# A change to a kernel

A Trainium2 kernel in raw Bass. Each change is traced through the code before it is run; then its result is given, and at the end why.

## The inputs

From the reference program:

~~~python
D_MODEL = 1024
BATCH = 1
SEQ = 1024
DEPTH = 2
DEC_BATCH = 1
DEC_SEQ = 32
PAST_LEN = 512
CHUNK = 64
QBLK = 128
PLE_DIM = 256
ROPE_THETA = 500000.0
EPS = 1e-6
NEG_INF = -1e30
A_HEADS = 8
A_DH = 64
A_WIDTH = A_HEADS * 2 * A_DH
A_ROT = A_DH // 4
B_HEADS = 16
B_DH = 64
B_WIDTH = B_HEADS * B_DH
N_A = (DEPTH + 1) // 2
N_B = DEPTH // 2
kernel_name = 'hybrid_diffattn_stickbreak_stream_step'
_drawn_inputs = setup_inputs
def setup_inputs(seed: int = 0) -> dict:
    key = jax.random.key(seed)
    ks = jax.random.split(key, 24)
    f32 = jnp.float32
    def nrm(k, shape, scale=1.0):
        return jax.random.normal(k, shape, f32) * scale
    return {
        'x_prompt': nrm(ks[0], (BATCH, SEQ, D_MODEL)),
        'x_sample': nrm(ks[1], (DEC_BATCH, DEC_SEQ, D_MODEL)),
        'cache_a_k': nrm(ks[2], (N_A, DEC_BATCH, PAST_LEN, A_HEADS, 2, A_DH)),
        'cache_a_v': nrm(ks[3], (N_A, DEC_BATCH, PAST_LEN, A_HEADS, 2 * A_DH)),
        'cache_b_k': nrm(ks[4], (N_B, DEC_BATCH, PAST_LEN, B_HEADS, B_DH)),
        'cache_b_v': nrm(ks[5], (N_B, DEC_BATCH, PAST_LEN, B_HEADS, B_DH)),
        'p_prompt': nrm(ks[6], (DEPTH, BATCH, SEQ, PLE_DIM)),
        'p_sample': nrm(ks[7], (DEPTH, DEC_BATCH, DEC_SEQ, PLE_DIM)),
        'a_norm_g': 1.0 + nrm(ks[8], (N_A, D_MODEL), 0.02),
        'a_w_in': nrm(ks[9], (N_A, D_MODEL, 4 * A_WIDTH), D_MODEL ** -0.5),
        'a_lam_q1': nrm(ks[10], (N_A, A_DH), 0.1),
        'a_lam_k1': nrm(ks[11], (N_A, A_DH), 0.1),
        'a_lam_q2': nrm(ks[12], (N_A, A_DH), 0.1),
        'a_lam_k2': nrm(ks[13], (N_A, A_DH), 0.1),
        'a_subln_g': 1.0 + nrm(ks[14], (N_A, 2 * A_DH), 0.02),
        'a_w_out': nrm(ks[15], (N_A, A_WIDTH, D_MODEL), A_WIDTH ** -0.5),
        'b_norm_g': 1.0 + nrm(ks[16], (N_B, D_MODEL), 0.02),
        'b_w_in': nrm(ks[17], (N_B, D_MODEL, 4 * B_WIDTH), D_MODEL ** -0.5),
        'b_w_out': nrm(ks[18], (N_B, B_WIDTH, D_MODEL), B_WIDTH ** -0.5),
        'ple_w_proj': nrm(ks[19], (DEPTH, PLE_DIM, D_MODEL), PLE_DIM ** -0.5),
        'ple_w_gate': nrm(ks[20], (DEPTH, D_MODEL, D_MODEL), D_MODEL ** -0.5),
        'final_norm_g': 1.0 + nrm(ks[21], (D_MODEL,), 0.02),
    }
def setup_inputs(seed=0):
    import zlib
    import numpy as np
    out = dict(_drawn_inputs(seed))
    spreads = {}
    factors = {'a_norm_g': 2.985,
     'a_lam_q1': 8.0,
     'a_subln_g': 7.198,
     'b_norm_g': 8.066,
     'final_norm_g': 7.545,
     'cache_a_v': 2.882,
     'cache_b_k': 2.742,
     'a_lam_q2': 3.006}
    for name, (base, spread) in spreads.items():
        noise = np.random.default_rng([zlib.crc32(name.encode()), seed]).standard_normal(out[name].shape)
        drawn = base * np.exp(spread * noise) if base else spread * noise
        out[name] = __import__('jax').numpy.asarray(drawn.astype(out[name].dtype))
    for name, factor in factors.items():
        out[name] = (out[name] * factor).astype(out[name].dtype)
    return out
~~~

## The kernel

This version passes the check below. Parts that the changes do not touch are left out, as marked.

~~~python
import math
from contextlib import ExitStack
import numpy as np
import concourse.bass as bass
from concourse import mybir
F32 = mybir.dt.float32
F32R = mybir.dt.float32r
ACT = mybir.ActivationFunctionType
ALU = mybir.AluOpType
AX = mybir.AxisListType
P = 128
D = 1024
KT = D // P
SEQ, DEC, PAST = 1024, 32, 512
ROWS = SEQ + DEC
NT = SEQ // P
PADDED = SEQ + P
GROUPS = D // P
DH = 64
STAGES = 4
PB = PAST // P
PLE = 256
PT = PLE // P
CHUNK = 64
# ... lines 25 to 31 stand in the diff
CREDIT = 1
class Count:
    def __init__(self, per, r):
        self.per, self.r, self.seen = per, r, {}
    def nth(self, x, k):
        return self.r * self.per[x] + k + CREDIT
    def before(self, x):
        return self.nth(x, 0)
    def all(self, x):
        return self.nth(x, self.per[x])
    def next(self, x):
        self.seen[x] = self.seen.get(x, 0) + 1
        return self.nth(x, self.seen[x])
# ... lines 45 to 55 left out
def three(pe, out, a, b, start, stop, **kw):
    pairs = [(a[0], b[0]), (a[1], b[0]), (a[0], b[1])]
    for n, (x, y) in enumerate(pairs):
        last = pe.matmul(out, x, y, start=start and n == 0, stop=stop and n == 2, **kw)
    return last
def norm_phase(nc, top, name, x_in, gain, ident, h, y_out=None):
    with ExitStack() as ctx:
        sb = lambda n, s, dt=F32: ctx.enter_context(nc.sbuf_tensor(f"{name}_{n}", s, dt))
# ... lines 64 to 67 left out
        rstd = sb("rstd", [P, 2])
        gb = sb("gb", [P, D])
        ps = ctx.enter_context(nc.psum_tensor(f"{name}_ps", [P, 2, KT, P], F32))
        per = {"gain": 16, "x_even": 16, "x_odd": 16, "sum": 2, "mean": 2, "log": 2, "rstd": 2, "h": 2,
            "turned": 2, "high": 2, "low": 2, "stored_even": 16, "stored_odd": 16, "fill": 1}
        S = semaphores(nc, ctx, name, per)
        loaded, stored = ("x_even", "x_odd"), ("stored_even", "stored_odd")
# ... lines 75 to 133 left out
        if y_out is None:
            @block.tensor
            def _(pe):
                def tile(at, t, u, n):
                    pe.wait_ge(S["h"], at.nth("h", u + 1))
                    pe.wait_ge(S["low"], at.nth("low", u - 1))
                    for k in range(KT):
                        last = pe.transpose(ps[:, u, k, 0:n], hn[0:n, u, k * P:(k + 1) * P], ident[0:n, 0:n])
                    last.then_inc(S["turned"], 1)
                rounds(pe, tile)
def attention_layer(nc, top, name, h, w_in, k_past, v_past, k_out, v_out, o_dram, consts, core):
    ident = consts["ident"]
    with ExitStack() as ctx:
        sb = lambda n, s, dt=F32: ctx.enter_context(nc.sbuf_tensor(f"{name}_{n}", s, dt))
        pb = lambda n, s: ctx.enter_context(nc.psum_tensor(f"{name}_{n}", s, F32))
        w = [sb("w_high", [P, KT, QC], F32R), sb("w_low", [P, KT, QC], F32R)]
        stage = sb("stage", [P, STAGES, QC])
        tok = sb("tok", [P, NT + 1, 3 * P])
        qk = [sb("qk_high", [P, 2, PADDED], F32R), sb("qk_low", [P, 2, PADDED], F32R)]
        kp = sb("kp", [P, PB, P])
# ... lines 154 to 166 stand in the diff
        table.update(core.TABLE)
        S = semaphores(nc, ctx, name, table)
        rows_ready = core.ROWS
        B = dict(tok=tok, qk=qk, kpt=kpt, vp=vp, gate=gate, gtmp=gtmp, o=o, pj=pj, acc=acc, sc=sc,
                 ident=ident, **core.memory(sb))
# ... lines 172 to 226 left out
        def _(act):
# ... lines 228 to 231 left out
            def body(r, more):
                at = Count(table, r)
                act.wait_ge(S["tok_stored"], at.before("tok_stored"))
                act.wait_ge(S["pv"], at.before("pv"))
                def turned_high(n):
                    act.wait_ge(S["turned"], at.next("turned"))
                    if n <= NT:
                        t, m = TILES[n]
                        out, src = qk[0][:, :, t * P:t * P + m], two[:, :, 0:m]
# ... lines 241 to 268 stand in the diff
            start_credits(dve, S)
            dve.memset(qk[0][:, :, ROWS:].bitcast(F32), 0.0)
            dve.memset(qk[1][:, :, ROWS:].bitcast(F32), 0.0)
            for q in range(DEC, P, DEC):
                dve.memset(tok[q:q + DEC, NT, :], 0.0)
            core.prepare(dve, B)
# ... lines 275 to 277 left out
            def body(r, more):
                at = Count(table, r)
                def turned_low(n):
                    dve.wait_ge(S["turned_high"], at.next("turned_high"))
                    if n <= NT:
                        t, m = TILES[n]
                        cols = slice(t * P, t * P + m)
                        out, sub, src = qk[1][:, :, cols], qk[0][:, :, cols], two[:, :, 0:m]
# ... lines 286 to 326 stand in the diff
            pe.wait_ge(S["fill"], 1 + 1)
            def body(r, more):
                at = Count(table, r)
                pe.wait_ge(S["w_low"], at.all("w_low"))
                pe.wait_ge(S[core.PJ_LEFT], at.before(core.PJ_LEFT))
                def project(t, n):
                    pe.wait_ge(S["tok_ready"], at.nth("tok_ready", t - 1))
                    rows = slice(t * P, t * P + n)
                    for k in range(KT):
                        last = three(pe, pj[0:n, t % 2, 0:3 * P], [x[:, k, rows] for x in h],
                                     [x[:, k, 0:3 * P] for x in w], k == 0, k == KT - 1)
                    last.then_inc(S["pj_tok"], 1)
                def turn(n):
                    if n == 0:
                        pe.wait_ge(S["o_ready"], at.before("o_ready"))
                    pe.wait_ge(S["turned_low"], at.nth("turned_low", n))
                    if n <= NT:
                        pe.wait_ge(S[rows_ready], at.nth(rows_ready, n + 1))
                        t, m = TILES[n]
                        if m < P:
                            pe.sem_inc(S["pe_tick"], 1)
                        for a in range(2):
                            last = pe.transpose(acc[:, a * P:a * P + m], tok[0:m, t, a * P:(a + 1) * P],
                                                ident[0:m, 0:m])
                    else:
                        pe.wait_ge(S["past"], at.nth("past", 32))
                        for b in range(PB):
                            last = pe.transpose(acc[:, b * P:(b + 1) * P], kp[:, b, :], ident[:, :])
                    last.then_inc(S["turned"], 1)
                for t, n in TILES:
# ... lines 357 to 384 stand in the diff
        return dict(p=[[sb(f"p{u}{c}", [P, SEQ]) for c in range(2)] for u in range(2)],
                    wt=sb("wt", [P, NT, QC]), mean=sb("mean", [P, P]), eps=sb("eps", [P, 1]),
                    mx=sb("mx", [P, 2, 2]), nm=sb("nm", [P, 2, 2]), sums=sb("sums", [P, 2, 2]),
                    ra=sb("ra", [P, 2, 4, 16]))
    def prepare(self, dve, B):
        dve.memset(B["mean"][:, :], 1.0 / P)
        dve.memset(B["eps"][:, :], EPS)
    def groups_of(self, u):
# ... lines 393 to 399 stand in the diff
            pool.wait_ge(S["rope"], at.nth("rope", t))
            x = tok[0:n, t, 0:2 * P].rearrange("p (c d) -> p c d", d=DH)
            xc, xs = ra[0:n, 0], ra[0:n, 1]
            pool.tensor_tensor(xc, x[:, :, 0:16], self.cos[0:n, t], ALU.mult)
            pool.tensor_tensor(xs, x[:, :, 0:16], self.sin[0:n, t], ALU.mult).then_inc(S["pool_link"], 1)
# ... lines 405 to 411 stand in the diff
            q0, n, nk = self.UNITS[u]
            if u:
                pe.wait_ge(S["probs"], at.nth("probs", 2 * u + c - 1))
            else:
                pe.wait_ge(S["probs"], at.before("probs"))
# ... lines 417 to 422 left out
            for rhs, k, kn in keys:
                last = three(pe, sc[0:n, 2 * c + k // 512, k % 512:k % 512 + kn],
                             [x[f, 0, q0:q0 + n] for x in B["qk"]], rhs, True, True)
            last.then_inc(S["scores"], 1)
        def turn_weights(u):
            q0, n, nk = self.UNITS[u]
            pe.wait_ge(S["weights"], at.nth("weights", u + 1))
            for k0, nb, rows in self.groups_of(u):
# ... lines 431 to 435 left out
                for b in range(nb):
                    k = (k0 + b) * P
                    last = pe.transpose(bank[:, b, :], p[u % 2][0][0:n, k:k + rows], B["ident"][0:n, 0:n])
                last.then_inc(S["w_turned"], 1)
                ring[0] += 1
        def values(c):
            c0, cn = CHUNKS[c]
# ... lines 443 to 447 left out
            if c == 2:
                for b in range(PB):
                    pe.matmul(acc[:, 0:cn], B["vp"][:, b, :], wt[:, b, 0:cn], start=b == 0, stop=False)
                last = pe.matmul(acc[:, 0:cn], B["tok"][0:DEC, NT, 2 * P:], wt[0:DEC, PB, 0:cn],
                                 start=False, stop=True)
            else:
                blocks = 4 * (c + 1)
                for b in range(blocks):
                    q = max(0, b * P - c0)
                    last = pe.matmul(acc[:, q:], B["tok"][:, b, 2 * P:], wt[:, b, q:],
                                     start=b == 0, stop=b == blocks - 1)
            last.then_inc(S["pv"], 1)
        def variance(c):
# ... lines 461 to 470 stand in the diff
            if u >= 1:
# ... lines 472 to 485 stand in the diff
            if u >= 2:
                act.wait_ge(S["w_turned"], at.nth("w_turned", sum(len(self.groups_of(x)) for x in range(u - 1))))
            act.wait_ge(S["neg_max"], at.next("neg_max"))
            act.activation(p[u % 2][c][0:n, 0:nk],
                                  sc[0:n, 2 * c:2 * c + 2, :].rearrange("p a n -> p (a n)")[:, 0:nk],
                                  ACT.Exp, bias=B["nm"][0:n, u % 2, c:c + 1],
                                  accum_out=B["sums"][0:n, u % 2, c:c + 1]).then_inc(S["probs"], 1)
        def move(u):
            q0, n, nk = self.UNITS[u]
            if u in (4, 8):
                act.wait_ge(S["pv"], at.nth("pv", u // 4))
            off = q0 % QC
            for k0, nb, rows in self.groups_of(u):
                act.wait_ge(S["w_turned"], at.next("w_turned"))
                bank = B["pj"][0:rows, ring[0] % 2, 0:nb * n].rearrange("p (b n) -> p b n", n=n)
                act.activation(wt[0:rows, k0:k0 + nb, off:off + n], bank, ACT.Copy).then_inc(S["moved"], 1)
                ring[0] += 1
# ... lines 503 to 510 stand in the diff
            act.activation(r, B["pj"][:, 2, 0:cn], ACT.Ln, bias=B["eps"][:, 0:1]).then_inc(S["log"], 1)
            act.wait_ge(S["log"], at.next("log"))
            act.activation(r, r, ACT.Exp, scale=-0.5).then_inc(S["rstd"], 1)
# ... lines 514 to 528 stand in the diff
            dve.wait_ge(S["scores"], at.next("scores"))
            s = sc[0:n, 2 * c:2 * c + 2, :].rearrange("p a n -> p (a n)")[:, 0:nk]
            if u < NT:
                dve.memset(s[0:CHUNK, nk - CHUNK:nk], NEG).then_inc(S["dve_link"], 1)
                dve.wait_ge(S["dve_link"], at.next("dve_link"))
            dve.reduce_max(mx[0:n, u % 2, c:c + 1], s, AX.X).then_inc(S["dve_link"], 1)
            dve.wait_ge(S["dve_link"], at.next("dve_link"))
            dve.tensor_scalar(nm[0:n, u % 2, c:c + 1], mx[0:n, u % 2, c:c + 1], -1.0, None, ALU.mult).then_inc(S["neg_max"], 1)
        def combine(u):
            q0, n, nk = self.UNITS[u]
            dve.wait_ge(S["probs"], at.next("probs"))
            dve.wait_ge(S["probs"], at.next("probs"))
            s, a, b = sums[0:n, u % 2], p[u % 2][0][0:n, 0:nk], p[u % 2][1][0:n, 0:nk]
            dve.reciprocal(s, s).then_inc(S["dve_link"], 1)
            dve.wait_ge(S["dve_link"], at.next("dve_link"))
            dve.tensor_scalar(s[:, 1:2], s[:, 1:2], self.neg_lam[0:n, 0:1], None, ALU.mult).then_inc(S["dve_link"], 1)
            dve.wait_ge(S["dve_link"], at.next("dve_link"))
            dve.tensor_scalar(b, b, s[:, 1:2], None, ALU.mult).then_inc(S["dve_link"], 1)
            dve.wait_ge(S["dve_link"], at.next("dve_link"))
            dve.scalar_tensor_tensor(out=a, in0=a, scalar=s[:, 0:1], in1=b, op0=ALU.mult, op1=ALU.add).then_inc(S["weights"], 1)
        def finish(c):
            c0, cn = CHUNKS[c]
            out = B["o"][:, c0:c0 + cn]
            dve.wait_ge(S["rstd"], at.next("rstd"))
            dve.tensor_tensor(out, B["acc"][:, 0:cn], out, ALU.mult).then_inc(S["dve_link"], 1)
# ... lines 554 to 567 stand in the diff
class StickBreaking:
# ... lines 569 to 579 stand in the diff
        return dict(m=[sb(f"m{i}", [P, QC]) for i in range(3)], s=[sb(f"s{i}", [P, QC]) for i in range(4)],
                    a=[sb(f"a{i}", [P, QC]) for i in range(4)], r=sb("r", [P, 2, 2, QC]),
                    rs=sb("rs", [P, 2, PB, DEC]), hide=sb("hide", [P, P], F32R),
# ... lines 583 to 590 left out
    def views(self, s, B):
        if self.UNITS[s][0] == 2:
            first = s % self.SLOTS
            assert first + 1 < self.SLOTS
            wide = lambda x: x[:, 0:2 * self.SN].rearrange("p (h n) -> p h n", h=2)
            return B["sc"][:, first:first + 2, 0:self.SN], wide(B["m"][s % 3]), wide(B["s"][s % 4]), wide(B["a"][s % 4])
        q, n, _ = self.span(s)
        return tuple(x[:, q:q + n] for x in (B["sc"][:, s % self.SLOTS, :], B["m"][s % 3], B["s"][s % 4], B["a"][s % 4]))
    def last_of(self, c):
# ... lines 600 to 606 stand in the diff
            c, b, hd = self.UNITS[s]
            slot = sc[:, s % self.SLOTS, :]
# ... lines 609 to 612 left out
            if c == 2:
                for b in range(self.SB):
                    for hd in range(2):
                        f = slice(hd * DH, (hd + 1) * DH)
                        keys = [x[f, b * P:(b + 1) * P] for x in B["kpt"]] if b < PB else [x[f, 1, SEQ:] for x in qk]
                        last = three(pe, self.views(s, B)[0][:, hd, b * DEC:(b + 1) * DEC], keys,
                                     [x[f, 0, SEQ:ROWS] for x in qk], b == 0, True, skip_group_check=True)
            else:
                q, n, _ = self.span(s)
                f = slice(hd * DH, (hd + 1) * DH)
                c0 = c * QC
                last = three(pe, slot[:, q:], [x[f, 1, b * P:(b + 1) * P] for x in qk],
                             [x[f, 0, c0 + q:c0 + QC] for x in qk], True, True, skip_group_check=True)
            last.then_inc(S["z"], 1)
        def after(s):
            c, b, hd = self.UNITS[s]
            slot, _, sp, _ = self.views(s, B)
            add = dict(start=False, stop=True, skip_group_check=True)
# ... lines 631 to 645 left out
        def values(s):
# ... lines 647 to 654 left out
            if c == 2:
                for b in range(self.SB):
                    for hd in range(2):
# ... lines 658 to 660 left out
                        last = pe.matmul(acc[f, 0:DEC], v, a[:, col:col + DEC], start=b == 0,
                                         stop=b == PB, skip_group_check=True)
            else:
                q = self.span(s)[0]
                f = slice(hd * DH, (hd + 1) * DH)
                last = pe.matmul(acc[f, q:], B["tok"][:, b, 2 * P + hd * DH:2 * P + (hd + 1) * DH], a[:, q:],
                                 start=b == 4 * c + 3, stop=b == 0, skip_group_check=True)
            if s == self.last_of(c):
                last.then_inc(S["pv"], 1)
        for s in range(self.N + 3):
            if s < self.N:
                scores(s)
            if 2 <= s < self.N + 2:
# ... lines 674 to 680 stand in the diff
                act.wait_ge(S["clamped"], at.next("clamped"))
                act.activation(m, m, ACT.Exp).then_inc(S["exp"], 1)
                act.wait_ge(S["exp"], at.next("exp"))
                act.activation(m, m, ACT.Ln, bias=1.0).then_inc(S["log"], 1)
            if s >= 2:
                j = s - 2
# ... lines 687 to 696 stand in the diff
            dve.memset(B["r"][:, c, :, :], 0.0).then_inc(S["r_zero"], 1)
        def softplus(s):
# ... lines 699 to 711 left out
                dve.tensor_tensor(sp[:, 0:P], sp[:, 0:P], strict[:, :], ALU.mult).then_inc(S["soft"], 1)
            else:
# ... lines 714 to 716 left out
                dve.tensor_tensor(new, new, strict_sample[:, :, :], ALU.mult).then_inc(S["dve_link"], 1)
                dve.wait_ge(S["dve_link"], at.next("dve_link"))
                rs = B["rs"]
                dve.tensor_copy(rs[:, :, PB - 1, :], new).then_inc(S["dve_link"], 1)
                dve.wait_ge(S["dve_link"], at.next("dve_link"))
                for b in reversed(range(PB - 1)):
                    ins = dve.tensor_tensor(rs[:, :, b, :], rs[:, :, b + 1, :], sp[:, :, (b + 1) * DEC:(b + 2) * DEC],
                                            ALU.add)
                    if b:
                        ins.then_inc(S["dve_link"], 1)
                        dve.wait_ge(S["dve_link"], at.next("dve_link"))
                    else:
                        ins.then_inc(S["soft"], 1)
        def finish(c):
            c0, cn = CHUNKS[c]
            dve.wait_ge(S["pv"], at.next("pv"))
            dve.wait_ge(S[f"o_stored{c}"], at.before(f"o_stored{c}"))
            dve.tensor_tensor(B["o"][:, c0:c0 + cn], B["acc"][:, 0:cn], B["gate"][:, c0:c0 + cn], ALU.mult).then_inc(S["o_ready"], 1)
        for s in range(self.N + 4):
            if s < self.N:
                slot, m, _, _ = self.views(s, B)
                dve.wait_ge(S["z"], at.next("z"))
                if s >= 3:
                    dve.wait_ge(S["soft"], at.nth("soft", s - 2))
                else:
                    dve.wait_ge(S["soft"], at.before("soft"))
                dve.tensor_scalar(m, slot, SOFT_MAX, None, ALU.min).then_inc(S["clamped"], 1)
            if 1 <= s <= self.N:
                softplus(s - 1)
# ... lines 746 to 754 stand in the diff
                q = self.span(s)[0]
                pool.wait_ge(S["soft"], at.nth("soft", s + 1))
# ... lines 757 to 762 stand in the diff
        pb = lambda n, s: ctx.enter_context(nc.psum_tensor(f"{name}_{n}", s, F32))
        NW = 2 * KT + PT
        w = [sb("w_high", [P, NW, D], F32R), sb("w_low", [P, NW, D], F32R)]
        stage = sb("stage", [P, 2, D])
        xt, x1, xo, sig = sb("xt", [P, D]), sb("x1", [P, D]), sb("xo", [P, D]), sb("sig", [P, D])
        pt = sb("pt", [P, PLE])
        ot = sb("ot", [P, KT, P])
        os_ = [sb("o_high", [P, KT, P], F32R), sb("o_low", [P, KT, P], F32R)]
        xs = [sb("x_high", [P, KT, P], F32R), sb("x_low", [P, KT, P], F32R)]
        ps_ = [sb("p_high", [P, PT, P], F32R), sb("p_low", [P, PT, P], F32R)]
        y, xtr, gt, pp = (pb(n, [P, 2, 512]) for n in ("y", "xtr", "gt", "pp"))
# ... lines 774 to 781 stand in the diff
            tile(0, P)
            with eng.Fori(1, NT) as t:
                tile(t, P)
            tile(NT, DEC)
        def done(x, t):
            return (t + 1) * per[x] + CREDIT
# ... lines 788 to 808 left out
        def _(act):
            act.preload_act_table_set("natural_log_exp_and_others")
            act.wait_ge(S["fill"], 1 + 1)
            def o_high(t, n):
# ... lines 813 to 835 stand in the diff
            o_high(0, P)
            for k in range(NW):
                act.wait_ge(S["w_odd" if k % 2 else "w_even"], 16 * (k // 2 + 1) + 1)
                act.activation(w[0][:, k, :], stage[:, k % 2, :], ACT.Copy).then_inc(S["w_high"], 1)
            tile(0, P, first=True)
            with act.Fori(1, NT - 1) as t:
# ... lines 842 to 848 stand in the diff
        def _(dve):
            start_credits(dve, S)
            dve.drain().then_inc(S["fill"], 1)
            def o_low(t, n):
                dve.wait_ge(S["o_high"], done("o_high", t))
                dve.tensor_tensor(os_[1][:, :, 0:n], ot[:, :, 0:n], os_[0][:, :, 0:n].bitcast(F32),
                                  ALU.subtract).then_inc(S["o_low"], 1)
            def residual(t, n):
                dve.wait_ge(S["y"], done("y", t))
                dve.wait_ge(S["x_loaded"], done("x_loaded", t))
                dve.wait_ge(S["copied"], done("copied", t - 1))
# ... lines 860 to 891 stand in the diff
                dve.tensor_tensor(w[1][:, k, :], stage[:, k % 2, :], w[0][:, k, :].bitcast(F32),
                                  ALU.subtract).then_inc(S["w_low"], 1)
            tile(0, P, first=True)
# ... lines 895 to 900 left out
        def _(pe):
            def product(out, n, parts, first_block, blocks):
                for half in range(2):
                    for k in range(blocks):
                        last = three(pe, out[0:n, half, :], [x[:, k, 0:n] for x in parts],
                                     [x[:, first_block + k, half * 512:(half + 1) * 512] for x in w],
                                     k == 0, k == blocks - 1)
# ... lines 908 to 914 stand in the diff
                pe.wait_ge(S["x_out"], done("x_out", t - 1))
                product(pp, n, ps_, 2 * KT, PT)
                product(gt, n, xs, KT, KT).then_inc(S["mixed"], 1)
            def turn(t, n):
                pe.wait_ge(S["x1"], done("x1", t))
                pe.wait_ge(S["p_loaded"], done("p_loaded", t))
                for k in range(KT):
                    pe.transpose(xtr[:, k // 4, k % 4 * P:k % 4 * P + n], x1[0:n, k * P:(k + 1) * P], ident[0:n, 0:n])
                for k in range(PT):
                    last = pe.transpose(y[:, 0, k * P:k * P + n], pt[0:n, k * P:(k + 1) * P], ident[0:n, 0:n])
                last.then_inc(S["turned"], 1)
# ... lines 926 to 937 left out
def head_constants(nc, top, lams, sub_gain, neg_lam, gain):
    lam_init = 0.8 - 0.6 * math.exp(-0.3 * 0)
    with ExitStack() as ctx:
        sb = lambda n, s: ctx.enter_context(nc.sbuf_tensor(f"lam_{n}", s, F32))
        rows, prod, dots = sb("rows", [P, 4, DH]), sb("prod", [P, 2, DH]), sb("dots", [P, 2])
        loaded, step, es = (top.enter_context(nc.semaphore(f"lam_{n}")) for n in ("loaded", "step", "exp"))
# ... lines 944 to 963 left out
def load_constants(nc, top, name, pairs):
    with ExitStack() as ctx:
        loaded = top.enter_context(nc.semaphore(f"{name}_loaded"))
# ... lines 967 to 972 left out
def build(nc, A, out):
    y, ak, av, bk, bv = out
    top = ExitStack()
    with top:
# ... lines 977 to 979 left out
        ident = top.enter_context(nc.sbuf_tensor("ident", [P, P], F32))
        load_constants(nc, top, "ident", [(ident[:, :], A["c_ident"])])
        with ExitStack() as a:
            sb = lambda n, s: a.enter_context(nc.sbuf_tensor(n, s, F32))
# ... lines 984 to 1050 left out
~~~

## The check

Each version is built for the chip and then run in the instruction-level simulator with its race detector on. The run must end, and the outputs must be finite and agree with the reference within bounds. A version can fail by a data race, a semaphore race, a deadlock, NaN or inf, wrong values, a read of memory that it has not written, or a refusal by the build. The simulator fills memory that was never written with NaN and refuses most reads of bytes that still belong to an earlier tile.

## Change 1, to the kernel above

~~~diff
--- before.py
+++ after.py
@@ -25,7 +25,6 @@
 EPS = 1e-6
 QC = 512
 NEG = -1e30
-CLAMP = 80.0
 SOFT_MAX = 40.0
 CHUNKS = [(0, QC), (QC, QC), (SEQ, DEC)]
 TILES = [(t, P) for t in range(NT)] + [(NT, DEC)]
@@ -154,13 +153,14 @@
         vp = sb("vp", [P, PB, P])
         kpt = [sb("kpt_high", [P, PAST], F32R), sb("kpt_low", [P, PAST], F32R)]
         gate = sb("gate", [P, ROWS])
-        gtmp = sb("gtmp", [P, QC])
+        gtmp = sb("gtmp", [P, 2, QC])
         o = sb("o", [P, ROWS])
         pj = pb("pj", [P, 3, 512])
         acc = pb("acc", [P, 512])
         sc = pb("sc", [P, 4, 512])
         table = dict(past=32, w_high=KT, w_low=KT, tok_ready=9, pj_tok=9, turned=10, turned_high=10,
-                     turned_low=10, tok_stored=64, g_ready=3, g_clamped=3, g_exp=3, g_done=3, pv=3,
+                     turned_low=10, tok_stored=64, g_ready=3, g_raw=3, g_clamped=3, g_exp=3, g_log=3,
+                     g_soft=3, g_sig=3, g_done=3, pv=3,
                      o_ready=3, pe_tick=0, fill=1)
         table.update({f"w_loaded{s}": 16 * KT // STAGES for s in range(STAGES)})
         table.update({f"o_stored{c}": 16 for c in range(3)})
@@ -241,28 +241,35 @@
                     else:
                         out, src = kpt[0][:, :], acc[:, :]
                     act.activation(out, src, ACT.Copy).then_inc(S["turned_high"], 1)
-                def g_exp(c):
+                def gate_raw(c):
                     c0, cn = CHUNKS[c]
+                    act.wait_ge(S["g_ready"], at.next("g_ready"))
+                    act.wait_ge(S["o_ready"], at.before("o_ready"))
+                    act.activation(gate[:, c0:c0 + cn], pj[:, 2, 0:cn], ACT.Copy).then_inc(S["g_raw"], 1)
+                def gate_log(c):
+                    g = gtmp[:, c % 2, 0:CHUNKS[c][1]]
                     act.wait_ge(S["g_clamped"], at.next("g_clamped"))
-                    act.activation(gate[:, c0:c0 + cn], gtmp[:, 0:cn], ACT.Exp, scale=-1.0).then_inc(S["g_exp"], 1)
+                    act.activation(g, g, ACT.Exp, scale=-1.0).then_inc(S["g_exp"], 1)
+                    act.wait_ge(S["g_exp"], at.next("g_exp"))
+                    act.activation(g, g, ACT.Ln, bias=1.0).then_inc(S["g_log"], 1)
+                def gate_sigmoid(c):
+                    g = gtmp[:, c % 2, 0:CHUNKS[c][1]]
+                    act.wait_ge(S["g_soft"], at.next("g_soft"))
+                    act.activation(g, g, ACT.Exp, scale=-1.0).then_inc(S["g_sig"], 1)
                 for t, n in TILES:
                     act.wait_ge(S["pj_tok"], at.next("pj_tok"))
                     act.activation(tok[0:n, t, 0:P], pj[0:n, t % 2, 0:P], ACT.Copy, scale=DH ** -0.5)
                     act.activation(tok[0:n, t, P:], pj[0:n, t % 2, P:3 * P], ACT.Copy).then_inc(S["tok_ready"], 1)
                     if t >= 2:
                         turned_high(t - 2)
-                g_exp(0)
-                turned_high(NT - 1)
-                g_exp(1)
-                turned_high(NT)
-                turned_high(NT + 1)
-                g_exp(2)
+                for k in range(NT - 1, NT + 2):
+                    turned_high(k)
                 def next_weights(k):
                     if more:
                         if k == 0:
                             act.wait_ge(S["g_ready"], at.all("g_ready"))
                         split_w_high(act, r + 1, k)
-                core.scalar(act, at, S, B, next_weights)
+                core.scalar(act, at, S, B, next_weights, (gate_raw, gate_log, gate_sigmoid))
             groups(act, body)
         @block.vector
         def _(dve):
@@ -286,41 +293,37 @@
                     else:
                         out, sub, src = kpt[1][:, :], kpt[0][:, :], acc[:, :]
                     dve.tensor_tensor(out, src, sub.bitcast(F32), ALU.subtract).then_inc(S["turned_low"], 1)
-                def clamp_gate(c):
+                def gate_clamp(c):
                     c0, cn = CHUNKS[c]
-                    dve.wait_ge(S["g_ready"], at.next("g_ready"))
-                    dve.tensor_scalar(gtmp[:, 0:cn], pj[:, 2, 0:cn], -CLAMP, None, ALU.max).then_inc(S["g_clamped"], 1)
-                def finish_gate(c):
+                    dve.wait_ge(S["g_raw"], at.next("g_raw"))
+                    if c == 2:
+                        dve.wait_ge(S["g_done"], at.nth("g_done", 1))
+                    dve.tensor_scalar(gtmp[:, c % 2, 0:cn], gate[:, c0:c0 + cn], -SOFT_MAX, None,
+                                      ALU.max).then_inc(S["g_clamped"], 1)
+                def gate_soft(c):
                     c0, cn = CHUNKS[c]
-                    g = gate[:, c0:c0 + cn]
-                    dve.wait_ge(S["g_exp"], at.next("g_exp"))
-                    dve.tensor_scalar(g, g, 1.0, None, ALU.add).then_inc(S["dve_link"], 1)
-                    dve.wait_ge(S["dve_link"], at.next("dve_link"))
-                    dve.reciprocal(g, g).then_inc(S["dve_link"], 1)
-                    dve.wait_ge(S["dve_link"], at.next("dve_link"))
-                    dve.tensor_tensor(g, pj[:, 2, 0:cn], g, ALU.mult).then_inc(S["g_done"], 1)
-                for n in range(NT - 1):
-                    turned_low(n)
-                clamp_gate(0)
-                finish_gate(0)
-                turned_low(NT - 1)
-                clamp_gate(1)
-                finish_gate(1)
-                turned_low(NT)
-                turned_low(NT + 1)
-                clamp_gate(2)
-                finish_gate(2)
+                    g = gtmp[:, c % 2, 0:cn]
+                    dve.wait_ge(S["g_log"], at.next("g_log"))
+                    dve.scalar_tensor_tensor(out=g, in0=gate[:, c0:c0 + cn], scalar=-1.0, in1=g, op0=ALU.mult,
+                                             op1=ALU.max).then_inc(S["g_soft"], 1)
+                for k in range(NT + 2):
+                    turned_low(k)
                 def next_weights(k):
                     if more:
                         split_w_low(dve, r + 1, k)
-                core.vector(dve, at, S, B, next_weights)
+                core.vector(dve, at, S, B, next_weights, (gate_clamp, gate_soft))
             groups(dve, body)
         @block.gpsimd
         def _(pool):
             pool.wait_ge(S["fill"], 1 + 1)
             def body(r, more):
                 at = Count(table, r)
-                core.gpsimd(pool, at, S, B)
+                def gate_product(c):
+                    c0, cn = CHUNKS[c]
+                    g = gate[:, c0:c0 + cn]
+                    pool.wait_ge(S["g_sig"], at.next("g_sig"))
+                    pool.tensor_tensor(g, g, gtmp[:, c % 2, 0:cn], ALU.mult).then_inc(S["g_done"], 1)
+                core.gpsimd(pool, at, S, B, gate_product)
             groups(pool, body)
         @block.tensor
         def _(pe):
@@ -357,28 +360,29 @@
                     project(t, n)
                     if t >= 2:
                         turn(t - 2)
-                for c, (c0, cn) in enumerate(CHUNKS):
-                    pe.wait_ge(S["g_done"], at.nth("g_done", c))
+                for k in range(NT - 1, NT + 2):
+                    turn(k)
+                def gate_project(c):
+                    c0, cn = CHUNKS[c]
                     if c == 0:
                         pe.wait_ge(S[core.G_LEFT], at.before(core.G_LEFT))
+                    else:
+                        pe.wait_ge(S["g_raw"], at.nth("g_raw", c))
                     for k in range(KT):
                         last = three(pe, pj[:, 2, 0:cn], [x[:, k, 3 * P:] for x in w],
                                      [x[:, k, c0:c0 + cn] for x in h], k == 0, k == KT - 1)
                     last.then_inc(S["g_ready"], 1)
-                    if c < 2:
-                        turn(NT - 1 + c)
-                    if c == 1:
-                        turn(NT + 1)
                 pe.wait_ge(S["turned_low"], at.all("turned_low"))
                 pe.wait_ge(S["tok_ready"], at.all("tok_ready"))
-                core.tensor(pe, at, S, B)
+                core.tensor(pe, at, S, B, gate_project)
             groups(pe, body)
 class DifferentialAttention:
     UNITS = [(qb * P, P, (qb + 1) * P) for qb in range(NT)] + [(SEQ, DEC, PAST + DEC)]
     CHUNK_END = {3: 0, 7: 1, 8: 2}
+    GATE_AT = (2, 3, 4)
     ROWS, PJ_LEFT, G_LEFT = "rope", "moved", "rstd"
     TABLE = dict(rope=9, pool_link=9, scores=18, neg_max=18, probs=18, weights=9, w_turned=14, moved=14,
-                 squared=3, var=3, log=3, rstd=3, dve_link=6 + 34 + 27 + 3)
+                 squared=3, var=3, log=3, rstd=3, dve_link=34 + 27 + 3)
     def __init__(self, lam, gain, cos, sin):
         self.neg_lam, self.gain, self.cos, self.sin = lam, gain, cos, sin
     def memory(self, sb):
@@ -393,7 +397,7 @@
         if u == NT:
             return [(0, PB, P), (PB, 1, DEC)]
         return [(k, min(4, u + 1 - k), P) for k in range(0, u + 1, 4)]
-    def gpsimd(self, pool, at, S, B):
+    def gpsimd(self, pool, at, S, B, gate_product):
         tok, ra = B["tok"], B["ra"]
         for t, n in TILES:
             pool.wait_ge(S["tok_ready"], at.next("tok_ready"))
@@ -405,7 +409,9 @@
             pool.wait_ge(S["pool_link"], at.next("pool_link"))
             pool.tensor_tensor(x[:, :, 0:8], xc[:, :, 0:8], xs[:, :, 8:16], ALU.subtract)
             pool.tensor_tensor(x[:, :, 8:16], xc[:, :, 8:16], xs[:, :, 0:8], ALU.add).then_inc(S["rope"], 1)
-    def tensor(self, pe, at, S, B):
+        for c in range(3):
+            gate_product(c)
+    def tensor(self, pe, at, S, B, gate_project):
         sc, pj, acc, wt, p = B["sc"], B["pj"], B["acc"], B["wt"], B["p"]
         ring = [0]
         def score(u, c):
@@ -461,10 +467,10 @@
             cn = CHUNKS[c][1]
             pe.wait_ge(S["squared"], at.next("squared"))
             if c == 0:
-                pe.wait_ge(S["g_done"], at.all("g_done"))
+                pe.wait_ge(S["g_raw"], at.all("g_raw"))
             else:
                 pe.wait_ge(S["rstd"], at.nth("rstd", c))
-            pe.matmul(pj[:, 2, 0:cn], B["mean"][:, :], B["gtmp"][:, 0:cn], start=True, stop=True).then_inc(S["var"], 1)
+            pe.matmul(pj[:, 2, 0:cn], B["mean"][:, :], B["gtmp"][:, 0, 0:cn], start=True, stop=True).then_inc(S["var"], 1)
         for u in range(NT + 1):
             for c in range(2):
                 score(u, c)
@@ -472,14 +478,17 @@
                 turn_weights(u - 1)
                 if u - 1 in self.CHUNK_END:
                     values(self.CHUNK_END[u - 1])
-            if u == 5:
+            if u in self.GATE_AT:
+                gate_project(u - self.GATE_AT[0])
+            if u == 6:
                 variance(0)
         variance(1)
         turn_weights(NT)
         values(2)
         variance(2)
-    def scalar(self, act, at, S, B, next_weights):
+    def scalar(self, act, at, S, B, next_weights, gate):
         p, sc, wt = B["p"], B["sc"], B["wt"]
+        gate_raw, gate_log, gate_sigmoid = gate
         ring = [0]
         def probs(u, c):
             q0, n, nk = self.UNITS[u]
@@ -503,8 +512,8 @@
         def norm(c):
             c0, cn = CHUNKS[c]
             act.wait_ge(S["pv"], at.next("pv"))
-            act.wait_ge(S["g_exp"], at.all("g_exp"))
-            act.activation(B["gtmp"][:, 0:cn], B["acc"][:, 0:cn], ACT.Square).then_inc(S["squared"], 1)
+            act.wait_ge(S["g_done"], at.all("g_done"))
+            act.activation(B["gtmp"][:, 0, 0:cn], B["acc"][:, 0:cn], ACT.Square).then_inc(S["squared"], 1)
             act.wait_ge(S["var"], at.next("var"))
             act.wait_ge(S[f"o_stored{c}"], at.before(f"o_stored{c}"))
             r = B["o"][:, c0:c0 + cn]
@@ -514,15 +523,23 @@
         for u in range(NT + 1):
             for c in range(2):
                 probs(u, c)
-            if u == 5:
+            if u == 6:
                 norm(0)
+            if u - 2 in self.GATE_AT:
+                gate_sigmoid(u - 2 - self.GATE_AT[0])
+            if u - 1 in self.GATE_AT:
+                gate_log(u - 1 - self.GATE_AT[0])
             if u >= 1:
                 move(u - 1)
-                next_weights(u - 1)
+            if u in self.GATE_AT:
+                gate_raw(u - self.GATE_AT[0])
+            if u > self.GATE_AT[-1]:
+                next_weights(2 * (u - 5))
+                next_weights(2 * (u - 5) + 1)
         norm(1)
         move(NT)
         norm(2)
-    def vector(self, dve, at, S, B, next_weights):
+    def vector(self, dve, at, S, B, next_weights, gate):
         sc, p, mx, nm, sums = B["sc"], B["p"], B["mx"], B["nm"], B["sums"]
         def maxima(u, c):
             q0, n, nk = self.UNITS[u]
@@ -554,14 +571,21 @@
             dve.wait_ge(S["dve_link"], at.next("dve_link"))
             dve.scalar_tensor_tensor(out=out, in0=out, scalar=self.gain[:, 0:1],
                                             in1=B["gate"][:, c0:c0 + cn], op0=ALU.mult, op1=ALU.mult).then_inc(S["o_ready"], 1)
+        gate_clamp, gate_soft = gate
         for u in range(NT + 1):
+            if u >= 1:
+                combine(u - 1)
             for c in range(2):
                 maxima(u, c)
-            if u >= 1:
-                combine(u - 1)
-                next_weights(u - 1)
-            if u == 5:
+            if u == 6:
                 finish(0)
+            if u - 2 in self.GATE_AT:
+                gate_soft(u - 2 - self.GATE_AT[0])
+            if u - 1 in self.GATE_AT:
+                gate_clamp(u - 1 - self.GATE_AT[0])
+            if u > self.GATE_AT[-1]:
+                next_weights(2 * (u - 5))
+                next_weights(2 * (u - 5) + 1)
         combine(NT)
         finish(1)
         finish(2)
@@ -569,11 +593,12 @@
     UNITS = [(c, b, hd) for c in range(2) for b in reversed(range(4 * (c + 1))) for hd in range(2)] + [(2, 0, 0)]
     N = len(UNITS)
     SLOTS = 4
+    GATE_AT = (4, 8, 12)
     SB = PB + 1
     SN = SB * DEC
-    ROWS, PJ_LEFT, G_LEFT = "tok_ready", "pv", "g_done"
+    ROWS, PJ_LEFT, G_LEFT = "tok_ready", "pv", "g_raw"
     DIAG = sum(c < 2 and b >= 4 * c for c, b, _ in UNITS)
-    TABLE = dict(z=N, clamped=N, exp=N, log=N, soft=N, after=N, a=N, running=24 - 4, r_zero=2, dve_link=6 + DIAG + 5)
+    TABLE = dict(z=N, clamped=N, exp=N, log=N, soft=N, after=N, a=N, running=24 - 4, r_zero=2, dve_link=DIAG + 5)
     def __init__(self, masks):
         self.masks = masks
     def memory(self, sb):
@@ -600,7 +625,7 @@
         return max(s for s, x in enumerate(self.UNITS) if x[0] == c)
     def running_before(self, s):
         return sum(self.UNITS[x][0] < 2 and self.UNITS[x][1] > 0 for x in range(s))
-    def tensor(self, pe, at, S, B):
+    def tensor(self, pe, at, S, B, gate_project):
         sc, acc, qk = B["sc"], B["acc"], B["qk"]
         tri, ones = self.masks["neg_tri"], self.masks["neg_ones"]
         def scores(s):
@@ -674,7 +699,10 @@
                 after(s - 2)
             if s >= 3:
                 values(s - 3)
-    def scalar(self, act, at, S, B, next_weights):
+            if s in self.GATE_AT:
+                gate_project(self.GATE_AT.index(s))
+    def scalar(self, act, at, S, B, next_weights, gate):
+        gate_raw, gate_log, gate_sigmoid = gate
         for s in range(self.N + 2):
             if s < self.N:
                 m = self.views(s, B)[1]
@@ -687,10 +715,17 @@
                 slot, _, _, a = self.views(j, B)
                 act.wait_ge(S["after"], at.next("after"))
                 act.activation(a, slot, ACT.Exp).then_inc(S["a"], 1)
-            if 3 <= s < 3 + 2 * KT and s % 2:
-                next_weights((s - 3) // 2)
-    def vector(self, dve, at, S, B, next_weights):
+            if s - 1 in self.GATE_AT:
+                gate_raw(self.GATE_AT.index(s - 1))
+            if s - 3 in self.GATE_AT:
+                gate_log(self.GATE_AT.index(s - 3))
+            if s - 5 in self.GATE_AT:
+                gate_sigmoid(self.GATE_AT.index(s - 5))
+            if 14 <= s < 14 + KT:
+                next_weights(s - 14)
+    def vector(self, dve, at, S, B, next_weights, gate):
         strict, strict_sample = self.masks["strict"], self.masks["strict_sample"]
+        gate_clamp, gate_soft = gate
         dve.wait_ge(S["running"], at.before("running"))
         dve.wait_ge(S["after"], at.before("after"))
         for c in range(2):
@@ -746,9 +781,13 @@
             for c in range(3):
                 if s - 3 == self.last_of(c):
                     finish(c)
-            if 3 <= s < 3 + 2 * KT and s % 2:
-                next_weights((s - 3) // 2)
-    def gpsimd(self, pool, at, S, B):
+            if s - 2 in self.GATE_AT:
+                gate_clamp(self.GATE_AT.index(s - 2))
+            if s - 4 in self.GATE_AT:
+                gate_soft(self.GATE_AT.index(s - 4))
+            if 14 <= s < 14 + KT:
+                next_weights(s - 14)
+    def gpsimd(self, pool, at, S, B, gate_product):
         pool.wait_ge(S["r_zero"], at.all("r_zero"))
         for s, (c, b, hd) in enumerate(self.UNITS):
             if c < 2 and b > 0:
@@ -757,6 +796,8 @@
                 pool.wait_ge(S["after"], at.nth("after", s + 1))
                 r = B["r"][:, c, hd, q:]
                 pool.tensor_tensor(r, r, B["s"][s % 4][:, q:], ALU.add).then_inc(S["running"], 1)
+            if s - 6 in self.GATE_AT:
+                gate_product(self.GATE_AT.index(s - 6))
 def mix_phase(nc, top, name, x_in, x_out, o_dram, p_in, w_out, w_gate, w_proj, ident):
     with ExitStack() as ctx:
         sb = lambda n, s, dt=F32: ctx.enter_context(nc.sbuf_tensor(f"{name}_{n}", s, dt))
@@ -774,8 +815,9 @@
         flat = lambda b, n: b[0:n, :, :].rearrange("p a n -> p (a n)")
         per = dict(
             w_even=16, w_odd=16, w_high=NW, w_low=NW, o_loaded=16, x_loaded=16, p_loaded=16, o_high=1,
-            o_low=1, y=1, x1=1, turned=1, x_high=1, x_low=1, mixed=1, clamped=1, sig_exp=1, copied=1,
-            x_out=1, stored=16, link=3, fill=1)
+            o_low=1, y=1, x1=1, turned=1, p_high=1, p_low=1, x_high=1, x_low=1, mixed=1, clamped=1, exp=1,
+            log=1, soft=1, sig=1, copied=1,
+            x_out=1, stored=16, link=1, fill=1)
         S = semaphores(nc, ctx, name, per)
         block = ctx.enter_context(nc.Block())
         def rounds(eng, tile):
@@ -813,23 +855,28 @@
                 act.wait_ge(S["o_loaded"], done("o_loaded", t))
                 act.wait_ge(S["y"], done("y", t - 1))
                 act.activation(os_[0][:, :, 0:n], ot[:, :, 0:n], ACT.Copy).then_inc(S["o_high"], 1)
-            def sigmoid_exp(t, n):
+            def sigmoid(t, n):
+                v = sig[0:n, :]
                 act.wait_ge(S["clamped"], done("clamped", t))
-                act.activation(sig[0:n, :], sig[0:n, :], ACT.Exp, scale=-1.0).then_inc(S["sig_exp"], 1)
+                act.activation(v, v, ACT.Exp, scale=-1.0).then_inc(S["exp"], 1)
+                act.wait_ge(S["exp"], done("exp", t))
+                act.activation(v, v, ACT.Ln, bias=1.0).then_inc(S["log"], 1)
+                act.wait_ge(S["soft"], done("soft", t))
+                act.activation(v, v, ACT.Exp, scale=-1.0).then_inc(S["sig"], 1)
             def send(t, n):
                 act.wait_ge(S["x_out"], done("x_out", t))
                 act.dma_start(x_out[bass.ds(t * P, n), :], xo[0:n, :]).then_inc(S["stored"], 16)
             def tile(t, n, first=False, last=False):
-                if not first:
-                    sigmoid_exp(t - 1, P)
-                    send(t - 1, P)
-                act.wait_ge(S["turned"], done("turned", t))
-                act.activation(xs[0][:, :, 0:n], xtr[:, :, :].rearrange("p a (k n) -> p (a k) n", n=P)[:, :, 0:n],
-                               ACT.Copy)
-                act.activation(ps_[0][:, :, 0:n], y[:, 0, 0:2 * P].rearrange("p (k n) -> p k n", n=P)[:, :, 0:n],
-                               ACT.Copy).then_inc(S["x_high"], 1)
                 if not last:
                     o_high(t + 1, DEC if isinstance(t, int) and t == NT - 1 else P)
+                act.wait_ge(S["turned"], done("turned", t))
+                act.activation(ps_[0][:, :, 0:n], y[:, 0, 0:2 * P].rearrange("p (k n) -> p k n", n=P)[:, :, 0:n],
+                               ACT.Copy).then_inc(S["p_high"], 1)
+                act.activation(xs[0][:, :, 0:n], xtr[:, :, :].rearrange("p a (k n) -> p (a k) n", n=P)[:, :, 0:n],
+                               ACT.Copy).then_inc(S["x_high"], 1)
+                if not first:
+                    sigmoid(t - 1, P)
+                    send(t - 1, P)
                 act.wait_ge(S["x1"], done("x1", t))
                 act.wait_ge(S["stored"], done("stored", t - 1))
                 act.activation(xo[0:n, :], x1[0:n, :], ACT.Copy).then_inc(S["copied"], 1)
@@ -842,7 +889,7 @@
                 tile(t, P)
             tile(NT - 1, P)
             tile(NT, DEC, last=True)
-            sigmoid_exp(NT, DEC)
+            sigmoid(NT, DEC)
             send(NT, DEC)
             act.wait_ge(S["stored"], done("stored", NT))
         @block.vector
@@ -860,32 +907,32 @@
                 dve.tensor_tensor(x1[0:n, :], xt[0:n, :], flat(y, n), ALU.add).then_inc(S["x1"], 1)
             def finish(t, n):
                 at = Count(per, t)
-                s = sig[0:n, :]
+                v = sig[0:n, :]
                 dve.wait_ge(S["mixed"], done("mixed", t))
                 dve.wait_ge(S["x_out"], done("x_out", t - 1))
-                dve.tensor_scalar(s, flat(gt, n), -CLAMP, None, ALU.max).then_inc(S["clamped"], 1)
-                dve.wait_ge(S["sig_exp"], done("sig_exp", t))
-                dve.tensor_scalar(s, s, 1.0, None, ALU.add).then_inc(S["link"], 1)
-                dve.wait_ge(S["link"], at.next("link"))
-                dve.reciprocal(s, s).then_inc(S["link"], 1)
-                dve.wait_ge(S["link"], at.next("link"))
-                dve.tensor_tensor(s, flat(pp, n), s, ALU.mult).then_inc(S["link"], 1)
+                dve.tensor_scalar(v, flat(gt, n), -SOFT_MAX, None, ALU.max).then_inc(S["clamped"], 1)
+                dve.wait_ge(S["log"], done("log", t))
+                dve.scalar_tensor_tensor(out=v, in0=flat(gt, n), scalar=-1.0, in1=v, op0=ALU.mult,
+                                         op1=ALU.max).then_inc(S["soft"], 1)
+                dve.wait_ge(S["sig"], done("sig", t))
+                dve.tensor_tensor(v, flat(pp, n), v, ALU.mult).then_inc(S["link"], 1)
                 dve.wait_ge(S["link"], at.next("link"))
                 dve.wait_ge(S["copied"], done("copied", t))
-                dve.tensor_tensor(xo[0:n, :], xo[0:n, :], s, ALU.add).then_inc(S["x_out"], 1)
+                dve.tensor_tensor(xo[0:n, :], xo[0:n, :], v, ALU.add).then_inc(S["x_out"], 1)
             def x_low(t, n):
+                dve.wait_ge(S["p_high"], done("p_high", t))
+                dve.tensor_tensor(ps_[1][:, :, 0:n], y[:, 0, 0:2 * P].rearrange("p (k n) -> p k n", n=P)[:, :, 0:n],
+                                  ps_[0][:, :, 0:n].bitcast(F32), ALU.subtract).then_inc(S["p_low"], 1)
                 dve.wait_ge(S["x_high"], done("x_high", t))
                 dve.tensor_tensor(xs[1][:, :, 0:n], xtr[:, :, :].rearrange("p a (k n) -> p (a k) n", n=P)[:, :, 0:n],
-                                  xs[0][:, :, 0:n].bitcast(F32), ALU.subtract)
-                dve.tensor_tensor(ps_[1][:, :, 0:n], y[:, 0, 0:2 * P].rearrange("p (k n) -> p k n", n=P)[:, :, 0:n],
-                                  ps_[0][:, :, 0:n].bitcast(F32), ALU.subtract).then_inc(S["x_low"], 1)
+                                  xs[0][:, :, 0:n].bitcast(F32), ALU.subtract).then_inc(S["x_low"], 1)
             def tile(t, n, first=False, last=False):
                 residual(t, n)
+                if not last:
+                    o_low(t + 1, DEC if isinstance(t, int) and t == NT - 1 else P)
+                x_low(t, n)
                 if not first:
                     finish(t - 1, P)
-                x_low(t, n)
-                if not last:
-                    o_low(t + 1, DEC if isinstance(t, int) and t == NT - 1 else P)
             o_low(0, P)
             for k in range(NW):
                 dve.wait_ge(S["w_high"], k + 1 + 1)
@@ -908,7 +955,7 @@
                 return last
             def out_product(t, n):
                 pe.wait_ge(S["o_low"], done("o_low", t))
-                pe.wait_ge(S["x_low"], done("x_low", t - 1))
+                pe.wait_ge(S["p_low"], done("p_low", t - 1))
                 product(y, n, os_, 0, KT).then_inc(S["y"], 1)
             def mix(t, n):
                 pe.wait_ge(S["x_low"], done("x_low", t))
~~~

### Trace

1. Hunks in order.
- CLAMP goes. `gtmp` becomes `[P, 2, QC]`. The table gains g_raw, g_log, g_soft and g_sig, 3 each.
- ACT: `g_exp` is replaced by `gate_raw`, `gate_log` and `gate_sigmoid`, passed to `core.scalar`.
- DVE: `gate_clamp` and `gate_soft` are passed to `core.vector`. Pool: `gate_product` writes `gate` and increments g_done.
- PE: `gate_project` into pj bank 2 is passed to `core.tensor`; all turns now precede it.
- DifferentialAttention: `GATE_AT = (2, 3, 4)`. variance, norm and finish of chunk 0 move from u 5 to u 6. `combine(u - 1)` moves before the maxima, `next_weights` is paired for u 5 to 8, and dve_link loses 6.
- StickBreaking: `GATE_AT = (4, 8, 12)`, G_LEFT becomes g_raw, and `next_weights` runs at s 14 to 21.
- mix_phase: new p_high, p_low, exp, log, soft and sig; reordered tile bodies; link=1.

2. Space: `gtmp` grows by 512*4 = 2048 bytes per partition. This is small, and the total cannot be formed from the printed lines.

3. Turns. PE turns 0..6 inside the projection loop and then `range(NT - 1, NT + 2)`, so 7, 8, 9. ACT does 0..6, then 7..9; DVE does `range(NT + 2)`. That is ten on each engine, matching turned=10. Closed.

4. Is the gate projection ordered in differential attention?
PE u=2: after `turn_weights(1)`, `gate_project(0)` waits for the previous round's rstd, which in round 0 is the credit. ACT u=2: `move(1)`, then `gate_raw(0)` waits g_ready 1+1 and increments g_raw. PE u=3: `gate_project(1)` waits `at.nth("g_raw", 1)`, met by ACT u=2. PE u=4 waits for g_raw of two, met by ACT u=3. Bank 2 is rewritten only after ACT has read it. Closed by `pe.wait_ge(S["g_raw"], at.nth("g_raw", c))`.

5. Does the reordered `combine` break `nm`, `mx` or `sums`? DVE at u runs `combine(u - 1)`, which waits both probs of unit u-1, before the maxima of u write slot u%2. Unit u-2's probs, the last reader of that nm slot, are then complete. Scores of u on PE wait probs 2u+c-1, which are unit u-1's, already reachable through its maxima. No cycle.

6. gtmp slots. Chunks 0, 1, 2 use slots 0, 1, 0. `gate_clamp(2)` runs at DVE u=5 and waits g_raw 3 and `at.nth("g_done", 1)`. Chunk 0's chain:
- gate_project(0): PE u=2; gate_raw(0): ACT u=2.
- gate_clamp(0): DVE u=3; gate_log(0): ACT u=3.
- gate_soft(0): DVE u=4; gate_sigmoid(0): ACT u=4.
- gate_product(0): Pool.
So slot 0's reader has finished before clamp 2 writes. Closed by that g_done wait.

7. Pool's product reads `gate` and gtmp after g_sig. ACT's sigmoid waited g_soft, and the DVE op before it read the raw gate, so the in-place Pool write follows every reader. All operands are SBUF, legal for GpSimd.

8. Is the last gate chunk complete where norm(0) needs it? With r=0:
ACT u=5: `gate_sigmoid(1)`, `gate_log(2)`, `move(4)`, then `next_weights(0)` and `(1)`.
ACT u=6: probs(6,0), probs(6,1), then
`if u == 6: norm(0)`
and only afterwards
`if u - 2 in self.GATE_AT: gate_sigmoid(u - 2 - self.GATE_AT[0])`, which is 6-2-2 = 2.
norm(0) has `act.wait_ge(S["g_done"], at.all("g_done"))`: 0*3+3+1 = 4. The semaphore starts with credit 1, so three products are needed.

9. Who gives the third g_done? Only `gate_product` increments it. `gate_product(2)` waits `at.next("g_sig")`, value 4, that is three sigmoids. g_sig has one source, `gate_sigmoid` on ACT. By u=6, before norm(0), it has run for chunks 0 (u=4) and 1 (u=5), leaving g_sig at 3. The third sits after norm(0) in the same ACT program. ACT waits for g_done 4, Pool for g_sig 4, and ACT cannot reach the increment. The Trainium skill's PSUM page describes the ScalarE queue as strict FIFO, so no later ACTIVATE passes the blocked wait.

10. Could another path satisfy it? The credit is already counted through `CREDIT = 1` in `Count.nth`, and g_done holds 1+2 = 3 < 4. Previous rounds do not help in round 0, and in a later round the target moves by 3.

11. A second cycle lies on DVE. At u=6 it runs `finish(0)`, which waits `S["rstd"]` from norm(0), before `gate_soft(6 - 2 - 2)`, and `gate_sigmoid(2)` waits g_soft 3. Even the sigmoid alone would therefore lack its input until norm(0) finished. PE at u=6 stops too, in `variance(0)` at `squared`.

12. Is u=6 reached? `move(4)` at ACT u=5 waits pv 1, given by `values(0)` at PE u=4. `next_weights(0)` waits all g_ready: `gate_project(2)` at PE u=4 precedes it. DVE `gate_clamp(2)` at u=5 needs g_done 1, available from ACT u=4. The bodies of split_w_high and split_w_low are left out. Nothing printed blocks earlier.

13. StickBreaking, briefly. Gate k: PE at s=4,8,12; raw at 5,9,13; clamp at 6,10,14; log at 7,11,15; soft at 8,12,16; sigmoid at 9,13,17; product on Pool at 10,14,18. finish(0) comes at s-3 = 7, so DVE s=10, after soft(0) at s=8. But finish(0) waits only pv and o_stored before reading `gate`, not g_done, while product(0) on Pool is ordered by g_sig alone. Does anything else order them? pv comes from values(7), behind a 8. Pool must do running additions, whose wait on `after` places them in its sequence, but the readers of `r` are in left-out lines. This stays possible and lies in a later layer.

14. mix_phase. DVE order for tile t: residual(t), o_low(t+1), x_low(t), finish(t-1). ACT: o_high(t+1), p_high and x_high, then sigmoid(t-1). o_high(t+1) waits y of t, produced by out_product(t) after `p_low` of t-1. The remaining PE tile order is left out. The sigmoid chain clamped, exp, log, soft, sig alternates engines without a visible cycle. This phase comes after the attention layer.

15. Weighing. The cycle of steps 8 to 11 is certain in the first group of differential attention, on every schedule. No unordered access appears in the printed lines before it. The possible g_done gap of step 13 would be met only later. The forecast is a hang, with ACT at norm(0), Pool at the third product and DVE at finish(0).

Verdict before the run: it deadlocks (chance of passing: 2 in 100).

### Result

The version deadlocked.

~~~text
DeadlockException: Deadlock detected!
simulate(): machine quiescent with 8 timeline(s) still parked — deadlock:
  Core 0: ACT waits for PL, PL waits for ACT.
  The program has branches, so an instruction said to be still to come may never run.
  Core 0: ACT is stuck at I-781 (Activation, kernel.py:516): la_g_done (Sem121) is 3 and must be >= 4. PL I-1924 (TensorTensor, kernel.py:325) adds 1 on each pass of its loop, and PL is stuck in that loop at I-1932; 5 more instructions would add to it.
  Core 0: PL is stuck at I-1932 (TensorTensor, kernel.py:325): la_g_sig (Sem120) is 3 and must be >= 4. ACT I-719 (Activation, kernel.py:258) adds 1 on each pass of its loop, and ACT is stuck in that loop at I-781; 5 more instructions would add to it.
  Core 0: PE is stuck at I-2581 (RegisterAlu, just before kernel.py:473): la_squared (Sem141) is 1 and must be >= 2. ACT I-781 (Activation, kernel.py:516) would add 1, but ACT is stuck at it; 5 more instructions would add to it.
  Core 0: DVE is stuck at I-1466 (TensorTensor, kernel.py:570): la_rstd (Sem144) is 1 and must be >= 2. ACT I-790 (Activation, kernel.py:522) would add 1, but comes 3 instructions after I-781, where ACT is stuck; 5 more instructions would add to it.
  Core 0: SP is stuck at I-8561 (FusedRegOps, just before kernel.py:178): la_w_low (Sem107) is 11 and must be >= 12. DVE I-1421 (TensorTensor, kernel.py:185) adds 1 on each pass of its loop, and DVE is stuck in that loop 
~~~

## Why change 1 failed

Another version passed the same check. Against the failing version (the hunks that bear on the fault; 5 others are left out):

~~~diff
--- before.py
+++ after.py
@@ -480,7 +480,7 @@
                     values(self.CHUNK_END[u - 1])
             if u in self.GATE_AT:
                 gate_project(u - self.GATE_AT[0])
-            if u == 6:
+            if u == 7:
                 variance(0)
         variance(1)
         turn_weights(NT)
@@ -509,11 +509,13 @@
                 bank = B["pj"][0:rows, ring[0] % 2, 0:nb * n].rearrange("p (b n) -> p b n", n=n)
                 act.activation(wt[0:rows, k0:k0 + nb, off:off + n], bank, ACT.Copy).then_inc(S["moved"], 1)
                 ring[0] += 1
-        def norm(c):
-            c0, cn = CHUNKS[c]
+        def square(c):
+            cn = CHUNKS[c][1]
             act.wait_ge(S["pv"], at.next("pv"))
             act.wait_ge(S["g_done"], at.all("g_done"))
             act.activation(B["gtmp"][:, 0, 0:cn], B["acc"][:, 0:cn], ACT.Square).then_inc(S["squared"], 1)
+        def norm(c):
+            c0, cn = CHUNKS[c]
             act.wait_ge(S["var"], at.next("var"))
             act.wait_ge(S[f"o_stored{c}"], at.before(f"o_stored{c}"))
             r = B["o"][:, c0:c0 + cn]
@@ -523,8 +525,6 @@
         for u in range(NT + 1):
             for c in range(2):
                 probs(u, c)
-            if u == 6:
-                norm(0)
             if u - 2 in self.GATE_AT:
                 gate_sigmoid(u - 2 - self.GATE_AT[0])
             if u - 1 in self.GATE_AT:
@@ -533,11 +533,17 @@
                 move(u - 1)
             if u in self.GATE_AT:
                 gate_raw(u - self.GATE_AT[0])
+            if u == 6:
+                square(0)
+            if u == 7:
+                norm(0)
             if u > self.GATE_AT[-1]:
                 next_weights(2 * (u - 5))
                 next_weights(2 * (u - 5) + 1)
+        square(1)
         norm(1)
         move(NT)
+        square(2)
         norm(2)
     def vector(self, dve, at, S, B, next_weights, gate):
         sc, p, mx, nm, sums = B["sc"], B["p"], B["mx"], B["nm"], B["sums"]
@@ -577,12 +584,12 @@
                 combine(u - 1)
             for c in range(2):
                 maxima(u, c)
-            if u == 6:
-                finish(0)
             if u - 2 in self.GATE_AT:
                 gate_soft(u - 2 - self.GATE_AT[0])
             if u - 1 in self.GATE_AT:
                 gate_clamp(u - 1 - self.GATE_AT[0])
+            if u == 8:
+                finish(0)
             if u > self.GATE_AT[-1]:
                 next_weights(2 * (u - 5))
                 next_weights(2 * (u - 5) + 1)
@@ -765,6 +772,7 @@
         def finish(c):
             c0, cn = CHUNKS[c]
             dve.wait_ge(S["pv"], at.next("pv"))
+            dve.wait_ge(S["g_done"], at.nth("g_done", c + 1))
             dve.wait_ge(S[f"o_stored{c}"], at.before(f"o_stored{c}"))
             dve.tensor_tensor(B["o"][:, c0:c0 + cn], B["acc"][:, 0:cn], B["gate"][:, c0:c0 + cn], ALU.mult).then_inc(S["o_ready"], 1)
         for s in range(self.N + 4):
~~~

The rule comes from the code: an engine runs its own program in order, so a wait cannot need an increment placed behind it.

At u=6, ACT calls `norm(0)` before `gate_sigmoid(u - 2 - self.GATE_AT[0])`. `norm(0)` waits `at.all("g_done")`, 0 + 3 + CREDIT = 4. Pool has done two products, so g_done is 1 + 2 = 3. Its third product waits for g_sig 4, but ACT has run the sigmoid only for chunks 0 and 1, at u=4 and u=5, leaving 3. The message prints exactly these values at I-781 and I-1932.

DVE closes a second cycle: `finish(0)` waits for rstd before `gate_soft(2)`, which the third sigmoid needs. PE stops in `variance(0)`.

The repair puts `square(0)` after the u=6 sigmoid, and DVE's `finish(0)` at u=8, behind the last `gate_soft` at u=6. Those two moves are a cure. Splitting `norm` and moving `variance(0)` to u=7 follow the new order.

A chip would hang too: the waits are real, and the Trainium skill's page on debugging hangs lists unsatisfiable semaphore waits as a cause of hangs. The chip was not run.

The trace in hindsight. The forecast was right. Steps 8 and 9 decided it: g_done 3 against 4, g_sig 3 against 4, both confirmed by the message. Step 11 found the DVE cycle; the message shows DVE at rstd 1, needing 2. The message's w_low of 11 (1 + 8 + 2) agrees with step 12 that u=5 completed, although the bodies of the weight splits were left out. Step 13's doubt stays unsettled, because StickBreaking was never reached and its lines are partly left out; the passing version adds a g_done wait in that `finish`. Step 14 rested on left-out PE order and is also unsettled.

To carry over. When staged work is threaded into another loop, check for every wait on an `at.all(...)` count that each engine on the chain behind the last increment issues its part before it blocks on a result of that wait.
